# Two hybrid token-mixing layers, a gated mixer block and sixteen-expert routing

A Trainium2 kernel in Tile, and a series of changes to it. Each change is traced through the code, then its result is given.

The kernel carries x of 256 rows by 1024 columns in SBUF through two layers, a second mixer block and a 16-expert feed-forward, then normalises and stores it. Working tiles come from an arena of one-slot tags: `get` takes a tag from a free list, `put` appends it again, and in the expert phase the free tags become weight buffers in `K.rg`. `moe_route` picks 32 tokens per expert, builds one-hot matrices and gathers token columns by matmul into `xsT`, for experts 0 to 7 at once and for experts 8 to 15 in `rest()` at e = 1. Each expert streams its weights through `ring` on the SyncE queue, with TensorE accumulating in 32-partition slices of PSUM banks and the outputs added back into x by VectorE. Tracked tile dependencies order the engines, and a slot is handed on only after every accessor of its tile.

## The inputs

The reference program's inputs, by name, type and shape:

~~~text
x: float32 [1, 256, 1024]
norm1_g: float32 [2, 1024]
w_in: float32 [2, 1024, 7680]
attn_q_norm_g: float32 [2, 64]
attn_k_norm_g: float32 [2, 64]
attn_sinks: float32 [2, 8]
w_attn_o: float32 [2, 512, 1024]
rwkv_shift_mu: float32 [2, 1792]
rwkv_w0: float32 [2, 512]
rwkv_w2: float32 [2, 64, 512]
rwkv_a0: float32 [2, 512]
rwkv_a2: float32 [2, 64, 512]
rwkv_g2: float32 [2, 128, 512]
rwkv_k_k: float32 [2, 512]
rwkv_k_a: float32 [2, 512]
rwkv_r_k: float32 [2, 8, 64]
rwkv_lnx_g: float32 [2, 512]
rwkv_lnx_b: float32 [2, 512]
w_rwkv_o: float32 [2, 512, 1024]
w_ret_o: float32 [2, 512, 1024]
w_out: float32 [2, 1024, 1024]
norm2_g: float32 [2, 1024]
w_ffn_gate: float32 [2, 1024, 2816]
w_ffn_up: float32 [2, 1024, 2816]
w_ffn_down: float32 [2, 2816, 1024]
c_2: float32 [1, 1024]
w_ada_2: float32 [1, 1024, 6144]
b_ada_2: float32 [1, 6144]
g_mix_2: float32 [1, 1024]
w_in_2: float32 [1, 1024, 3600]
b_in_2: float32 [1, 3600]
conv_qk_w_2: float32 [1, 3, 1024]
conv_qk_b_2: float32 [1, 1024]
mlstm_norm_g_2: float32 [1, 512]
conv_hy_w_2: float32 [1, 3, 1536]
conv_hy_b_2: float32 [1, 1536]
hy_w1_2: float32 [1, 33, 64]
hy_b1_2: float32 [1, 64]
hy_w2_2: float32 [1, 64, 64]
hy_b2_2: float32 [1, 64]
hy_w3_2: float32 [1, 64, 2048]
hy_freq_2: float32 [1, 64]
hy_deltas_2: float32 [1, 2048]
hy_bias_2: float32 [1, 2, 512]
hyena_norm_g_2: float32 [1, 512]
w_out_2: float32 [1, 1024, 1024]
g_ffn_2: float32 [1, 1024]
w_router_2: float32 [1, 1024, 16]
w_gate_2: float32 [1, 16, 1024, 2048]
w_up_2: float32 [1, 16, 1024, 2048]
w_down_2: float32 [1, 16, 2048, 1024]
g_final_2: float32 [1024]
~~~

## The kernel

This version passes the check below. Parts that the changes do not touch are left out, as marked.

~~~python
import math
from contextlib import ExitStack
import concourse.bass as bass
import concourse.tile as tile
from concourse import mybir
from concourse._compat import with_exitstack
F32 = mybir.dt.float32
F32R = mybir.dt.float32r
I32 = mybir.dt.int32
AF = mybir.ActivationFunctionType
ALU = mybir.AluOpType
PSUM = bass.MemoryType.PSUM
MUL, ADD, SUB, MAX, MIN = ALU.mult, ALU.add, ALU.subtract, ALU.max, ALU.min
P = 128
T = 256
D = 1024
DEPTH = 2
DFF = 2816
EXP_NEG_HALF = math.exp(-0.5)
NEG_BIG = -1.0e30
class Cols:
    def __init__(self):
        self.off, self.n = {}, 0
    def add(self, name, width):
        self.off[name] = (self.n, width)
        self.n += width
    def __getitem__(self, name):
        return self.off[name]
def const_cols():
    c = Cols()
    for name, w in (("ident", 128), ("ones", 128), ("gmask", 4)):
        c.add(name, w)
    return c
def const1_cols():
    c = Cols()
    for name, w in (
        ("bones", 128), ("hsel", 64), ("hselT", 256), ("mra", 128), ("lvl", 320), ("m1", 64),
        ("i64", 64), ("scanm", 256), ("cos", 256), ("sin", 256), ("perm", 128), ("band", 256),
    ):
        c.add(name, w)
    return c
def layer_cols():
    c = Cols()
    for name, w in (
        ("n1", 8), ("n2", 8), ("mu", 14), ("w0", 4), ("a0", 4), ("kk", 4), ("ka", 4), ("rk", 4),
        ("lg", 4), ("lb", 4), ("qg", 1), ("kg", 1), ("sink", 8),
    ):
        c.add(name, w)
    return c
def block2_cols():
    c = Cols()
    for name, w in (
        ("gmix", 8), ("gffn", 8), ("c", 8), ("negt", 2), ("hy", 3), ("bg", 1), ("bhx", 12), ("chw", 36), ("chb", 12),
        ("bqk", 8), ("cqw", 24), ("cqb", 8), ("mng", 4), ("hng", 4), ("bo", 4), ("bada", 48),
    ):
        c.add(name, w)
    return c
def const2_cols():
    c = Cols()
    for name, w in (("triu", 128), ("tril", 128), ("mtriu", 128), ("mtril", 128), ("gsel", 128), ("gselT", 512), ("iota", 32)):
        c.add(name, w)
    return c
CC = const_cols()
C1 = const1_cols()
LC = layer_cols()
BC = block2_cols()
C2 = const2_cols()
class Arena:
    late = False
    def join(self, o):
        self.free += o.free
        self.of.update(o.of)
    def __init__(self, pool, n, pre="a"):
        self.pool, self.free, self.of, self.cnt, self.pre = pool, [f"{pre}{i}" for i in range(n)], {}, 0, pre
        self.low = n
    def get(self, shape=(P, 2, 256), dt=F32):
        tag = self.free.pop(-1 if self.late else 0)
        self.low = min(self.low, len(self.free))
        self.cnt += 1
        t = self.pool.tile(list(shape), dt, tag=tag, name=f"{self.pre}t{self.cnt}")
        self.of[id(t)] = (t, tag)
        return t
    def put(self, *ts):
        for t in ts:
            _, tag = self.of.pop(id(t))
            self.free.append(tag)
class Core:
    def __init__(self, ctx, tc):
        self.ctx, self.tc, self.nc = ctx, tc, tc.nc
        self.n = 0
    def pool(self, name, bufs, ctx=None, **kw):
        return (ctx or self.ctx).enter_context(self.tc.tile_pool(name=name, bufs=bufs, reuse_waits="tile", **kw))
    def nm(self, s):
        self.n += 1
        return f"{s}{self.n}"
    def ps(self, shape, tag="mx", n="ps"):
        return getattr(self, tag).tile([P] + list(shape), F32, tag=tag, name=self.nm(n))
    def st(self, shape, tag, bufs=1, dt=F32):
        return self.sm.tile([P] + list(shape), dt, tag=tag, name=self.nm(tag), bufs=bufs)
    def k2(self, shape=(2, 256), dt=F32):
        return self.st(shape, "k2", 2, dt)
    def mm(self, out, lhsT, rhs, start, stop, **kw):
        self.nc.tensor.matmul(out, lhsT, rhs, start=start, stop=stop, skip_group_check=True, **kw)
    def tr(self, out, in_):
        n = in_.shape[0]
        self.nc.tensor.transpose(out, in_, self.ident[0:n, 0:n])
    def act(self, out, in_, f, **kw):
        self.nc.scalar.activation(out, in_, f, **kw)
    def cp(self, out, in_):
        self.nc.scalar.copy(out, in_)
    def vcp(self, out, in_):
        self.nc.vector.tensor_copy(out, in_)
    def tt(self, out, a, b, op):
        self.nc.vector.tensor_tensor(out, a, b, op)
    def ts(self, out, a, s1, s2, op0, op1=None):
        if op1 is None:
            self.nc.vector.tensor_scalar(out, a, s1, None, op0=op0)
        else:
            self.nc.vector.tensor_scalar(out, a, s1, s2, op0=op0, op1=op1)
    def stt(self, out, a, s, b, op0, op1):
        self.nc.vector.scalar_tensor_tensor(out, a, s, b, op0=op0, op1=op1)
    def split(self, hi, lo, src):
        self.cp(hi, src)
        self.tt(lo, src, hi.bitcast(F32), SUB)
    def rsqrt_cols(self, out, x, t, h):
        v = self.nc.vector
        n = x.shape[-1]
        v.tensor_scalar(t.bitcast(I32), x.bitcast(I32), 1, None, op0=ALU.logical_shift_right)
        v.tensor_scalar(out.bitcast(I32), t.bitcast(I32), -1.0, float(0x5F3759DF), op0=MUL, op1=ADD)
        self.ts(h, x, -0.5, None, MUL)
        for _ in range(3):
            for i in range(n):
                c = slice(i, i + 1)
                self.stt(t[:, c], out[:, c], out[:, c], h[:, c], MUL, MUL)
            self.stt(out, t, 1.5, out, ADD, MUL)
    def rsqrt(self, out, x, t):
        v = self.nc.vector
        v.tensor_scalar(t.bitcast(I32), x.bitcast(I32), 1, None, op0=ALU.logical_shift_right)
        v.tensor_scalar(out.bitcast(I32), t.bitcast(I32), -1.0, float(0x5F3759DF), op0=MUL, op1=ADD)
        for _ in range(3):
            self.tt(t, out, out, MUL)
            self.stt(t, t, -0.5, x, MUL, MUL)
            self.stt(out, t, 1.5, out, ADD, MUL)
    def group_rstd(self, sqs, sel, scale, eps, clamp=None, tag="mx"):
        ps = self.ps([64], tag, "ss")
        for n, (b, s) in enumerate(sqs):
            for g in range(4):
                self.mm(ps[32 * g:32 * g + 32, :], sel[:, b * 32:b * 32 + 32], s[:, 64 * g:64 * g + 64],
                        n == 0, n == len(sqs) - 1)
        x, t, r = (self.st([64], tag + n, 2) for n in ("gx", "gt", "gr"))
        if clamp is None:
            self.ts(x[:], ps[:], scale, eps, MUL, ADD)
        else:
            self.ts(x[:], ps[:], clamp, None, MAX)
        self.rsqrt(r[:], x[:], t[:])
        ex = self.st([4, 64], tag + "gex", 2)
        self.tt(ex[:], r[:].unsqueeze(1).to_broadcast([P, 4, 64]),
                self.c("gmask").unsqueeze(2).to_broadcast([P, 4, 64]), MUL)
        return ex
    def group_bc(self, out, ex, selT, b):
        self.mm(out, selT[:, b * 128:b * 128 + 128], ex[:].rearrange("p a b -> p (a b)"), True, True)
    def wload(self, src, a):
        raw = self.rawp.tile([P, 1024], F32, tag="raw", name=self.nm("raw"))
        n = 1
        for s in src.shape[1:]:
            n *= s
        self.nc.sync.dma_start(raw[:, :n].rearrange("p (a b) -> p a b", a=a), src)
        return self.wsplit(raw, n)
    def wsplit(self, raw, n=1024):
        hi = self.whp.tile([P, 1024], F32R, tag="whi", name=self.nm("whi"))
        lo = self.whp.tile([P, 1024], F32R, tag="wlo", name=self.nm("wlo"))
        self.split(hi[:, :n], lo[:, :n], raw[:, :n])
        return hi, lo
    def cols(self, w, c0, ncol=256):
        return lambda h: self.wload(w[:, 4 * h:4 * h + 4, c0:c0 + ncol], 4)
    def proj_cm(self, load, H, ncol=256):
        nb = ncol // 128
        ps = self.ps([2, 256], "pj", "pj")
        first = True
        for h in range(2):
            w = load(h)
            for b in range(nb):
                for k4 in range(4):
                    k = h * 4 + k4
                    sl = slice(k4 * ncol + b * 128, k4 * ncol + b * 128 + 128)
                    for i, (wi, hj) in enumerate(((0, 0), (0, 1), (1, 0))):
                        self.mm(ps[:, b, :], w[wi][:, sl], H[hj][:, k, :], first, h == 1 and k4 == 3 and i == 2)
                        first = False
        return ps
    def proj_tm(self, load, H):
        ps = self.ps([2, 256], "pj", "pj")
        for h in range(2):
            self.tm_half(load(h), H, h, ps)
        return ps
    def tm_half(self, w, H, h, ps):
        for i in range(2):
            for k4 in range(4):
                k = h * 4 + k4
                for n, (wi, hj) in enumerate(((0, 0), (0, 1), (1, 0))):
                    self.mm(ps[:, i, :], H[hj][:, k, i * 128:i * 128 + 128], w[wi][:, k4 * 256:k4 * 256 + 256],
                            h == 0 and i == 0 and k4 == 0 and n == 0, h == 1 and k4 == 3 and n == 2)
    def ring(self, src, a):
        col = []
        slot = self.rg.pop(0)
        self.rg.append(slot)
        for pool, tag, w in slot:
            c = 512 * len(col)
            t = pool.tile([P, w], F32, tag=tag, name=self.nm("ring"))
            if w == 2048 or a == 1:
                s = src if w == 2048 else src[:, :, c:c + w]
                self.nc.sync.dma_start(t[:].rearrange("p (a b) -> p a b", a=a), s)
            else:
                o = c % 1024
                self.nc.sync.dma_start(t[:], src[:, c // 1024, o:o + w])
            col += [t[:, o:o + 512] for o in range(0, w, 512)]
        return col
    def arena_ring(self, tags):
        f = [(self.A.pool, t, 512) for t in tags]
        self.rg += [f[n:n + 4] for n in range(0, len(f) - 3, 4)]
    def row_rstd(self, x, junk):
        ss, t, r, h2 = self.st([4], "ss", 2), self.st([2], "sst", 2), self.st([2], "ssr", 2), self.st([2], "ssh", 2)
        s2 = self.st([2], "ss2", 2)
        for i in range(2):
            for h in range(2):
                self.act(junk(i, h), x[:, i, h * 512:h * 512 + 512], AF.Square, accum_out=ss[:, 2 * i + h:2 * i + h + 1])
        sv = ss[:].rearrange("p (i h) -> p i h", i=2)
        self.tt(s2[:].unsqueeze(2), sv[:, :, 0:1], sv[:, :, 1:2], ADD)
        self.ts(s2[:], s2[:], 1.0 / D, 1e-6, MUL, ADD)
        self.rsqrt_cols(r[:], s2[:], t[:], h2[:])
        return r
    def norm_rows(self, x):
        xn = [[self.A.get((P, 512)) for _ in range(2)] for _ in range(2)]
        r = self.row_rstd(x, lambda i, h: xn[i][h][:])
        for h in range(2):
            for i in range(2):
                self.ts(xn[i][h][:], x[:, i, h * 512:h * 512 + 512], r[:, i:i + 1], None, MUL)
        return xn
    def norm_T(self, x, gain, bias=None, tag="mx"):
        xn = self.norm_rows(x)
        hi = self.hp.tile([P, 8, T], F32R, tag="hTh", name=self.nm("hTh"))
        lo = self.hp.tile([P, 8, T], F32R, tag="hTl", name=self.nm("hTl"))
        for k2 in range(4):
# ... lines 243 to 247 left out
            for kk in range(2):
                k = k2 * 2 + kk
                if bias is None:
                    self.act(hi[:, k, :], ps[:, kk, :], AF.Copy, scale=gain[:, k:k + 1])
                    self.stt(lo[:, k, :], ps[:, kk, :], gain[:, k:k + 1], hi[:, k, :].bitcast(F32), MUL, SUB)
                else:
                    tmp = self.st([256], "hb", 2)
                    self.ts(tmp[:], ps[:, kk, :], gain[:, k:k + 1], bias[:, k:k + 1], MUL, ADD)
                    self.split(hi[:, k, :], lo[:, k, :], tmp[:])
        self.A.put(*xn[0], *xn[1])
        return hi, lo
def fl(t):
    return t[:].rearrange("p a b -> p (a b)")
BC3 = lambda ap, n: ap.unsqueeze(1).to_broadcast([P, n, ap.shape[-1]])
def rwkv_unit(K, pv, wl, u, z, zw, lw, sg, tap):
    A, nc = K.R, K.nc
    zr, zk, zv = z
    lp = lambda n: K.lp(pv, n)[:, 2 * u:2 * u + 2]
    c8 = lambda t: t[:].rearrange("p b (c t) -> p (b c) t", c=4)
    cq = lambda t: t[:].rearrange("p b (m q t) -> p (b m) q t", m=2, q=2)
    hw = K.st([4], "hw", 2)
    K.ts(hw[:, 0:2], lp("w0"), 0.5, None, MUL)
    K.ts(hw[:, 2:4], lp("a0"), 0.5, None, MUL)
    ps, pa = K.ps([2, 256], "rx", n="lo"), K.ps([2, 256], "rx", n="la")
    for c in range(2):
        b = 2 * u + c
# ... lines 274 to 276 left out
    for c in range(2):
        K.act(ld[:, c, :], ps[:, c, :], AF.Tanh, scale=0.5, bias=hw[:, c:c + 1])
        K.act(tha[:, c, :], pa[:, c, :], AF.Tanh, scale=0.5, bias=hw[:, 2 + c:3 + c])
    K.ts(ld[:], ld[:], 1.0, -0.5 * EXP_NEG_HALF, ADD, MUL)
    cum = A.get()
    for c in range(2):
        nc.vector.tensor_tensor_scan(cum[:, c, :], K.c1("scanm"), ld[:, c, :], 0.0, op0=MUL, op1=ADD)
    A.put(ld)
    G = K.st([8, 65], "gpad", 2)
    nc.vector.memset(G[:, :, 0:1], 1.0)
    K.act(G[:, :, 1:65], c8(cum), AF.Exp)
    gi = A.get()
    K.act(gi[:], cum[:], AF.Exp, scale=-1.0)
    A.put(cum)
    kn, sq = A.get(), A.get()
    for c in range(2):
        K.act(sq[:, c, :], zk[:, c, :], AF.Square, scale=lp("kk")[:, c:c + 1])
    ex = K.group_rstd([(c, sq[:, c, :]) for c in range(2)], K.c1("hsel"), 1.0, 0.0, clamp=1e-24, tag="rx")
    A.put(sq)
# ... lines 296 to 307 left out
    KB, RA = K.st([4, 2, 128], "KB"), K.st([8, 128], "RA", 2)
# ... lines 309 to 322 left out
    SC = [[A.get((P, 4, 128)) for _ in range(2)] for _ in range(2)]
    X, Y = K.st([8, 64], "iX", 2), K.st([8, 64], "iY")
# ... lines 325 to 334 left out
    VW = [A.get((P, 2, 4, 64)) for _ in range(2)]
# ... lines 336 to 342 left out
    KT = [A.get((P, 3, 128)) for _ in range(2)]
# ... lines 344 to 352 left out
    for lv in range(5):
# ... lines 354 to 362 left out
        if lv < 4:
            Y = K.st([8, 64], "iY")
# ... lines 365 to 373 left out
    S = None
    for c in range(4):
        m, q = c // 2, c % 2
        br = half(1 - q)
        if S is None:
            U = mv[br, m]
        else:
            Ut = K.st([4, 64], "uu", 2)
            U = Ut[br]
# ... lines 383 to 397 left out
        if c < 3:
# ... lines 399 to 410 left out
            S = Sn
# ... lines 412 to 444 left out
def rotate(K, t):
    ps = K.ps([2, 256], n="sw")
    for c in range(2):
        K.mm(ps[:, c, :], K.c1("perm"), t[:, c, :], True, True)
    K.tt(t[:], t[:], BC3(K.c1("cos"), 2), MUL)
    tm = K.k2()
    K.tt(tm[:], ps[:], BC3(K.c1("sin"), 2), MUL)
    K.tt(t[:], t[:], tm[:], ADD)
# ... lines 453 to 552 left out
def layer(K, l, x, W, tap, mid, low, side):
    A, nc = K.A, K.nc
    pv = K.pvp.tile([P, LC.n], F32, tag="pv", name=K.nm("pv"))
    nc.sync.dma_start(pv[:], W["lpar"][l])
    wl = K.pvp.tile([P, 1024], F32, tag="wl", name=K.nm("wl"))
# ... lines 558 to 561 left out
    H = K.norm_T(x, K.lp(pv, "n1"))
# ... lines 563 to 566 left out
    def shifted(c0, blk):
        dst = K.R.get()
        ps = K.proj_cm(cols(c0), H)
        for c in range(2):
            d, g = dst[:, c, :], blk + c
            K.act(d, ps[:, c, :], AF.Copy, scale=m1[:, g:g + 1])
            K.stt(d[:, 1:256], ps[:, c, 0:255], mu[:, g:g + 1], d[:, 1:256], MUL, ADD)
        return dst
# ... lines 575 to 587 left out
    def plain(c0):
        d = A.get()
        K.cp(d[:], K.proj_cm(cols(c0), H)[:])
        return d
    def silu2(c0):
        g = A.get()
        ps = K.proj_cm(cols(c0), H)
        K.act(g[:], ps[:], AF.Tanh, scale=0.5)
        K.stt(g[:], g[:], 1.0, ps[:], ADD, MUL)
        return g
# ... lines 598 to 604 left out
    def qload(u):
        def load(h):
            raw = K.rawp.tile([P, 1024], F32, tag="raw", name=K.nm("raw"))
            rv = raw[:].rearrange("p (k h c d) -> p k h c d", k=4, h=2, c=2)
            for c in range(2):
                for hh in range(2):
                    nc.sync.dma_start(rv[:, :, hh, c, :], wq[:, 4 * h:4 * h + 4, c, 2 * u + hh, :])
            return K.wsplit(raw)
        return load
# ... lines 614 to 622 left out
    for br, wn in ((2, "w_ret_o"), (0, "w_attn_o"), (1, "w_rwkv_o")):
# ... lines 624 to 634 left out
        for s in range(4):
            wsrc = W[wn][l][:, s * 256:s * 256 + 256]
            if br == 0:
                raw = K.rawp.tile([P, 1024], F32, tag="raw", name=K.nm("raw"))
# ... lines 639 to 662 left out
    M = (K.hp.tile([P, 8, T], F32R, tag="hTh", name=K.nm("mTh")),
         K.hp.tile([P, 8, T], F32R, tag="hTl", name=K.nm("mTl")))
# ... lines 665 to 681 left out
    NF = DFF // 256
    def down(f, h):
        for c in range(2):
            w = K.wload(wd[:, 2 * f + c:2 * f + c + 1, :], 1)
            for i in range(2):
                for n in range(2):
                    for q, (wi, hj) in enumerate(((0, 0), (0, 1), (1, 0))):
                        K.mm(acc[2 * i + n][:], h[hj][:, c, i * 128:i * 128 + 128],
                             w[wi][:, n * 512:n * 512 + 512], f == 0 and c == 0 and q == 0,
                             f == NF - 1 and c == 1 and q == 2)
# ... lines 692 to 713 left out
def ada_steps(K, W, mc):
    nc = K.nc
    wa = W["w_ada"].rearrange("(k p) n -> p k n", p=P)
    for n in range(12):
        acc = K.adp.tile([P, 512], F32, tag="aac", name=K.nm("aac"), bufs=2)
        for k in range(8):
            raw = K.adp.tile([P, 512], F32, tag="ara", name=K.nm("ara"), bufs=3)
# ... lines 721 to 733 left out
def row_bc(K, mc, m, out, tag):
    for h in range(2):
        ps = K.ps([512], tag, "mr")
        for q in range(4):
            k = 8 * m + 4 * h + q
            K.mm(ps[:, q * 128:q * 128 + 128], mc[:, k:k + 1].to_broadcast([P, P]), K.ident, True, True)
        K.cp(out[h], ps[:])
# ... lines 741 to 753 left out
def hyena_spectra(K, W, out):
# ... lines 755 to 771 left out
    F = [K.R.get((P, 4, 128)) for _ in range(2)]
# ... lines 773 to 776 left out
    for o in range(2):
# ... lines 778 to 796 left out
        def product(lhs, rhs):
            ps = K.ps([512], tag="rx", n="sp")
            for tt in range(2):
                K.mm(ps[:], lhs(tt), rhs[tt][:], tt == 0, tt == 1)
            return ps
        yield
        Q = []
# ... lines 804 to 809 left out
        R = []
# ... lines 811 to 817 left out
    yield
def conv3(K, ps, dst, bias, w, cb):
    u = K.st([258], "cu", 3)
    K.nc.gpsimd.memset(u[:, 0:1], 0.0)
    K.nc.gpsimd.memset(u[:, 257:258], 0.0)
    K.act(u[:, 1:257], ps, AF.Identity, bias=bias)
    K.act(dst, u[:, 1:257], AF.Identity, bias=cb, scale=w(1))
    K.stt(dst, u[:, 0:256], w(0), dst, MUL, ADD)
    K.stt(dst, u[:, 2:258], w(2), dst, MUL, ADD)
def mlstm(K, q, k, vx, sgo, gT, tap):
# ... lines 828 to 858 left out
    M = K.st([3, 384], "mrow")
# ... lines 860 to 881 left out
    for h in range(4):
        E = K.ps([2, 256], "ac", "E")
        K.mm(E[:], K.c("ident")[0:4, h:h + 1].to_broadcast([4, P]), nM[0:4].rearrange("p d t -> p (d t)"), True, True)
        S = K.ps([2, 256], "ac", "S")
# ... lines 886 to 945 left out
def hyena_conv(K, u, spec, F):
    A = K.A
# ... lines 948 to 963 left out
def mixer2(K, x, W, mc, gt1, spectra, steps, route, tap):
# ... lines 965 to 968 left out
    H = K.norm_T(x, sv, mc[:, 0:8])
    for _ in steps:
        pass
    F = spectra[2]
# ... lines 973 to 1014 left out
    for g, nm in ((2, "z"), (0, "x1"), (1, "x2")):
        hyo[nm] = []
        for s in range(2):
            t = A.get()
            ps = K.proj_cm(cols(2064 + g * 512 + s * 256), H)
            for c in range(2):
                blk = g * 4 + 2 * s + c
                conv3(K, ps[:, c, :], t[:, c, :], p2("bhx")[:, blk:blk + 1],
                      lambda j: p2("chw")[:, j * 12 + blk:j * 12 + blk + 1], p2("chb")[:, blk:blk + 1])
            hyo[nm].append(t)
    tok = {}
    for nm in ("z", "x1"):
        tok[nm] = [A.get((P, 512)) for _ in range(2)]
        for i in range(2):
            ps = K.ps([512], "rx", n="zt")
            for b in range(4):
                K.tr(ps[:, b * 128:b * 128 + 128], hyo[nm][b // 2][:, b % 2, i * 128:i * 128 + 128])
            K.cp(tok[nm][i][:], ps[:])
        A.put(*hyo[nm])
    CI = [A.get(), A.get()]
    for i in range(2):
        nc.sync.dma_start(fl(CI[i]), W["dfti"][:, i * 512:i * 512 + 512])
    Y = hyena_conv(K, tok["z"], spectra[0], F)
# ... lines 1038 to 1044 left out
    A.put(*tok["x1"], *Y)
    A.late = True
    Y = hyena_conv(K, z1, spectra[1], F)
    A.put(*z1, *spectra[1], *F)
    ym = []
    sqs = []
    for b2 in range(2):
# ... lines 1052 to 1057 left out
        K.tt(z2[:], ps[:], hyo["x2"][b2][:], MUL)
        K.act(sq[:], z2[:], AF.Square)
        ym.append(z2)
        sqs.append(sq)
    A.put(*hyo["x2"], *CI, *Y)
    ex = K.group_rstd([(b, sqs[b // 2][:, b % 2, :]) for b in range(4)], K.c2("gsel"), 1.0 / 128, 1e-6, tag="rx")
# ... lines 1064 to 1071 left out
    M = (K.hp.tile([P, 8, T], F32R, tag="hTh", name=K.nm("mTh")),
         K.hp.tile([P, 8, T], F32R, tag="hTl", name=K.nm("mTl")))
    for s, y in ((2, ym[0]), (3, ym[1]), (0, yx[0]), (1, yx[1])):
        K.split(M[0][:, 2 * s:2 * s + 2, :], M[1][:, 2 * s:2 * s + 2, :], y[:])
    A.put(*ym, *yx)
    wo = W["w_out2"].rearrange("(k p) n -> p k n", p=P)
    pso = [K.ps([2, 256], t, "wo") for t in ("pj", "pj", "ac", "ac")]
    for h in range(2):
        for s in range(4):
            K.tm_half(K.cols(wo, s * 256)(h), M, h, pso[s])
    for s in range(4):
        tm = A.get()
        K.tt(tm[:], pso[s][:], BC3(gt1[s // 2][:, (s % 2) * 256:(s % 2) * 256 + 256], 2), MUL)
        xs = x[:, :, s * 256:s * 256 + 256]
        K.tt(xs, xs, tm[:], ADD)
        A.put(tm)
        route.add(s)
    tap("x2_mid", fl(x))
class Router:
    def __init__(self, K, x, W, mc):
        self.K, self.x = K, x
        self.sv = K.pp.tile([P, 8], F32, tag="sv2", name="sv2")
        K.stt(self.sv[:], mc[:, 32:40], 1.0, K.p2("gffn"), ADD, MUL)
        self.sb = mc[:, 24:32]
        wr, self.wsv = K.st([8, 16], "wr"), K.st([8, 16], "wsv")
        K.nc.sync.dma_start(wr[:], W["w_router"].rearrange("(k p) n -> p k n", p=P))
        K.tt(self.wsv[:], wr[:], self.sv[:].unsqueeze(2).to_broadcast([P, 8, 16]), MUL)
        ps = K.ps([16], "rx", "lb")
        for k in range(8):
            K.mm(ps[:], self.sb[:, k:k + 1].to_broadcast([P, P]), wr[:, k, :], k == 0, k == 7)
        self.lb = K.st([16], "lbs")
        K.cp(self.lb[:], ps[:])
        self.ss = K.st([2, 4], "rss")
        self.lg = None
    def add(self, s):
        K = self.K
        if self.lg is None:
            self.lg = K.ps([2, 16], "rx", "lg")
        xT, junk = K.A.get(), K.A.get()
        ps = K.ps([2, 256], n="tp")
        for kk in range(2):
            k = 2 * s + kk
            for i in range(2):
                K.tr(ps[:, kk, i * 128:i * 128 + 128], self.x[:, i, k * 128:k * 128 + 128])
        K.cp(xT[:], ps[:])
        for i in range(2):
            K.act(junk[:, i, :], self.x[:, i, s * 256:s * 256 + 256], AF.Square, accum_out=self.ss[:, i, s:s + 1])
        for i in range(2):
            for kk in range(2):
                K.mm(self.lg[:, i, :], xT[:, kk, i * 128:i * 128 + 128], self.wsv[:, 2 * s + kk, :],
                     s == 0 and i == 0 and kk == 0, s == 3 and kk == 1)
        K.A.put(xT, junk)
    def logits(self):
        K = self.K
        s2, t, r, h2 = K.st([2], "rs2"), K.st([2], "rst"), K.st([2], "rsr"), K.st([2], "rsh")
        K.nc.vector.tensor_reduce(s2[:], self.ss[:], axis=mybir.AxisListType.X, op=ADD)
        K.ts(s2[:], s2[:], 1.0 / D, 1e-6, MUL, ADD)
        K.rsqrt_cols(r[:], s2[:], t[:], h2[:])
        lg = K.st([2, 16], "lgs")
        for i in range(2):
            K.stt(lg[:, i, :], self.lg[:, i, :], r[:, i:i + 1], self.lb[:], MUL, ADD)
        return r, lg
def moe_route(K, x, W, route, tap):
    A, nc = K.A, K.nc
    sv, sb = route.sv, route.sb
    io = K.st([32], "iota")
    nc.sync.dma_start(io[:], W["cst2"][:, C2["iota"][0]:C2["iota"][0] + 32])
    rs, lg = route.logits()
    af, m, s = K.st([2, 16], "aff"), K.st([2], "am"), K.st([2], "as")
    nc.vector.tensor_reduce(m[:], lg[:], axis=mybir.AxisListType.X, op=MAX, negate=True)
    for i in range(2):
        K.act(af[:, i, :], lg[:, i, :], AF.Exp, bias=m[:, i:i + 1], accum_out=s[:, i:i + 1])
    nc.vector.reciprocal(s[:], s[:])
    K.tt(af[:], af[:], s[:].unsqueeze(2).to_broadcast([P, 2, 16]), MUL)
    ps = K.ps([256], n="aT")
    for i in range(2):
        K.tr(ps[0:16, i * 128:i * 128 + 128], af[:, i, :])
    aT, wk, sel, cs = (K.st([256], n) for n in ("lw", "sg", "sk", "cs"))
    K.cp(aT[0:16, :], ps[0:16, :])
    m8 = K.st([8], "m8")
    cur = aT
    for r in range(4):
        nc.vector.max(out=m8[0:16, :], in_=cur[0:16, :])
        nc.vector.match_replace(out=wk[0:16, :], in_to_replace=m8[0:16, :], in_values=cur[0:16, :], imm_value=-1.0)
        cur = wk
    K.ts(sel[0:16, :], wk[0:16, :], 0.0, None, ALU.is_lt)
    nc.vector.memset(aT[0:16, :], 1.0)
    nc.vector.tensor_tensor_scan(cs[0:16, :], aT[0:16, :], sel[0:16, :], 0.0, op0=MUL, op1=ADD)
    K.tt(cs[0:16, :], cs[0:16, :], sel[0:16, :], MUL)
    ps = K.ps([2, 16], n="sT")
    for i in range(2):
        K.tr(ps[:, i, :], cs[0:16, i * 128:i * 128 + 128])
    si = K.st([2, 16], "si")
    K.cp(si[:], ps[:])
    xh, xl = ([[A.get((P, 512), F32R) for _ in range(2)] for _ in range(2)] for _ in range(2))
    for h in range(2):
        for i in range(2):
            t = A.get((P, 512))
            nc.gpsimd.tensor_scalar(t[:], x[:, i, h * 512:h * 512 + 512], rs[:, i:i + 1], None, op0=MUL)
            K.cp(xh[i][h][:], t[:])
            nc.gpsimd.tensor_tensor(xl[i][h][:], t[:], xh[i][h][:].bitcast(F32), op=SUB)
            A.put(t)
    one = [[A.get((P, 8, 32), F32R) for _ in range(2)] for _ in range(2)]
    xsT = [K.mp.tile([P, 8, 8, 32], F32, tag=f"xsT{g}", name=f"xsT{g}") for g in range(2)]
    og = K.mp.tile([P, 2, 16, 32], F32, tag="og", name="og")
    def gather(g, pool, tag):
        for i in range(2):
            K.tt(one[g][i][:], si[:, i, 8 * g:8 * g + 8].unsqueeze(2).to_broadcast([P, 8, 32]), BC3(io[:], 8), ALU.is_equal)
        for k in range(8):
            ps = pool.tile([P, 8, 32], F32, tag=tag, name=K.nm("xs"))
            for i in range(2):
                for n, xp in enumerate((xh, xl)):
                    K.mm(ps[:], xp[i][k // 4][:, (k % 4) * 128:(k % 4) * 128 + 128], one[g][i][:], i == 0 and n == 0,
                         i == 1 and n == 1)
            if k % 2:
                K.act(xsT[g][:, k], ps[:], AF.Identity, scale=sv[:, k:k + 1], bias=sb[:, k:k + 1])
            else:
                K.ts(xsT[g][:, k], ps[:], sv[:, k:k + 1], sb[:, k:k + 1], MUL, ADD)
        for i in range(2):
            K.tt(og[:, i, 8 * g:8 * g + 8], one[g][i][:].bitcast(F32),
                 af[:, i, 8 * g:8 * g + 8].unsqueeze(2).to_broadcast([P, 8, 32]), MUL)
    gather(0, K.ac, "ac")
    def rest():
        gather(1, K.et, "et")
        free = len(A.free)
        for t in (xh, xl, one):
            A.put(*t[0], *t[1])
        return A.free[free:]
    return xsT, og, rest
def moe(K, x, W, xsT, og, rest, gt2, mc, gfin, tap):
    nc = K.nc
    wgs, wus, wds = W["w_gate"], W["w_up"], W["w_down"]
    for e in range(16):
        if e == 1:
            K.arena_ring(rest())
        if e == 4:
            for h in range(2):
                nc.sync.dma_start(gfin[h][:], W["gfin"][:, h * 512:h * 512 + 512].to_broadcast([P, 512]))
        pg = K.eg.tile([P, 512], F32, tag="eg", name=K.nm("eg"))
        pu = K.eg.tile([P, 512], F32, tag="eg", name=K.nm("eu"))
        for ps, w in ((pg, wgs), (pu, wus)):
            wv = w[e].rearrange("(k p) n -> p k n", p=P)
            for k in range(8):
                raw = K.ring(wv[:, k:k + 1, :], 1)
                for j in range(4):
                    K.mm(ps[32 * j:32 * j + 32, :], xsT[e // 8][:, k, e % 8, :], raw[j], k == 0, k == 7)
        if e == 0:
            row_bc(K, mc, 5, [g[:] for g in gt2], "eo")
        th = K.es.tile([P, 512], F32, tag="eth", name=K.nm("eth"), bufs=1)
        K.act(th[:], pg[:], AF.Tanh, scale=0.5)
        K.stt(th[:], th[:], 1.0, pg[:], ADD, MUL)
        K.stt(th[:], th[:], 0.5, pu[:], MUL, MUL)
        pt = K.et.tile([P, 4, 128], F32, tag="et", name=K.nm("et"))
        for b in range(4):
            K.tr(pt[:, b, :], th[:, b * 128:b * 128 + 128])
        hT = K.es.tile([P, 4, 128], F32, tag="ehT", name=K.nm("ehT"), bufs=1)
        K.cp(hT[:], pt[:])
        pt = K.et.tile([P, 2, 128], F32, tag="et", name=K.nm("et"))
        for i in range(2):
            g4 = K.es.tile([P, 4, 32], F32, tag="eg4", name=K.nm("eg4"))
            nc.gpsimd.tensor_copy(g4[:], og[:, i, e, :].unsqueeze(1).to_broadcast([P, 4, 32]))
            K.tr(pt[:, i, :], g4[:].rearrange("p a b -> p (a b)"))
        sc = K.es.tile([P, 2, 128], F32, tag="esc", name=K.nm("esc"))
        K.cp(sc[:], pt[:])
        wv = wds[e].rearrange("(j b p) n -> p b j n", j=4, b=4)
        pd = [K.ed.tile([P, 512], F32, tag="ed", name=K.nm("ed")) for _ in range(2)]
        for b in range(4):
            raws = [K.ring(wv[:, b, 2 * j2:2 * j2 + 2, :], 2) for j2 in range(2)]
            for n in range(2):
                for j in range(4):
                    K.mm(pd[n][32 * j:32 * j + 32, :], hT[:, b, 32 * j:32 * j + 32],
                         raws[j // 2][2 * (j % 2) + n], b == 0, b == 3)
        y = K.es.tile([P, 2, 512], F32, tag="ey", name=K.nm("ey"), bufs=1)
        for n in range(2):
            K.tt(y[:, n, :], pd[n][:], gt2[n][:], MUL)
        for n in range(2):
            for i in range(2):
                ps = K.eo.tile([P, 512], F32, tag="eo", name=K.nm("eo"))
                K.mm(ps[:], sc[:, i, :], y[:, n, :], True, True)
                xs = x[:, i, n * 512:n * 512 + 512]
                K.tt(xs, xs, ps[:], ADD)
def finish(K, x, junk, gfin, out):
    nc = K.nc
    xs = lambda i, h: x[:, i, h * 512:h * 512 + 512]
    r = K.row_rstd(x, lambda i, h: junk[h][:])
    ov = out[0].rearrange("(i p) d -> p i d", p=P)
    for i in range(2):
        for h in range(2):
            K.stt(xs(i, h), xs(i, h), r[:, i:i + 1], gfin[h][:], MUL, MUL)
            nc.sync.dma_start(ov[:, i, h * 512:h * 512 + 512], xs(i, h))
NA1 = 18
NR1 = 16
NA2 = 30
NRING = 3
NRING2 = 2
NRAW = 4
NWH = 3
def model(tc, W, out, taps=None):
    with ExitStack() as ctx:
        K = Core(ctx, tc)
        nc = tc.nc
        taps = taps or {}
        def tap(n, v):
            if n in taps:
                nc.sync.dma_start(taps[n], v)
        cpl = K.pool("const", 1)
        K.pp = cpl
        cst = cpl.tile([P, CC.n], F32, tag="cst", name="cst")
        x = cpl.tile([P, 2, D], F32, tag="x", name="x")
        p2 = cpl.tile([P, BC.n], F32, tag="p2", name="p2")
        nc.sync.dma_start(x[:], W["x"][0].rearrange("(i p) d -> p i d", p=P))
        nc.sync.dma_start(cst[:], W["cst"])
        nc.sync.dma_start(p2[:], W["p2"])
        col = lambda t, C: (lambda n: t[:, C[n][0]:C[n][0] + C[n][1]])
        K.c, K.p2 = col(cst, CC), col(p2, BC)
        K.lp = lambda pv, n: col(pv, LC)(n)
        K.ident = K.c("ident")
        K.dec = W["dec"]
        pc = ctx.enter_context(ExitStack())
        K.pj, K.mx, K.rx, K.ac = (K.pool(n, 2, pc, space=PSUM) for n in ("pj", "mx", "rx", "ac"))
        mc = cpl.tile([P, 48], F32, tag="mc", name="mc")
        K.hp, K.rawp, K.whp = K.pool("hp", 1), K.pool("rawp", NRAW), K.pool("whp", NWH)
        ap = K.pool("arena", 1)
        K.A, K.R = Arena(ap, NA1), Arena(ap, NR1, "r")
        with ExitStack() as c1:
            K.sm = K.pool("sm", 1, c1)
            K.pvp = K.pool("pvp", 1, c1)
            K.adp = K.pool("adp", 1, c1)
            ct1 = K.st([C1.n], "cst1")
            nc.sync.dma_start(ct1[:], W["cst1"])
            K.c1 = col(ct1, C1)
            ada = ada_steps(K, W, mc)
            spectra = []
            steps = hyena_spectra(K, W, spectra)
            layer(K, 0, x, W, tap, lambda: next(ada), lambda: None, lambda: next(ada))
            layer(K, 1, x, W, tap, lambda: next(steps), lambda: next(steps), lambda: next(ada))
            next(ada)
        K.A.join(K.R)
        K.R = K.A
        rg = K.pool("rg", 1, side="right")
        with ExitStack() as c1:
            rt = K.sm = K.pool("rt", 1, c1)
            route = Router(K, x, W, mc)
            with ExitStack() as c2:
                K.sm = K.pool("sm2", 1, c2)
                ct2 = K.st([C2.n], "cst2")
                nc.sync.dma_start(ct2[:], W["cst2"])
                K.c2 = col(ct2, C2)
                gt1 = [K.A.get((P, 512)) for _ in range(2)]
                row_bc(K, mc, 2, [g[:] for g in gt1], "mx")
                mixer2(K, x, W, mc, gt1, spectra, steps, route, tap)
                K.A.put(*gt1)
            K.sm = rt
            K.mp = K.pool("mp", 1, side="right")
            xsT, og, rest = moe_route(K, x, W, route, tap)
        pc.close()
        with ExitStack() as c3:
            K.eg, K.et, K.ed, K.eo = (K.pool(n, 2, c3, space=PSUM) for n in ("eg", "et", "ed", "eo"))
            K.sm, K.es = K.pool("sm4", 1, c3), K.pool("es", 2, c3)
            rg2 = K.pool("rg2", 1, c3)
            gt2, gfin = ([K.A.get((P, 512)) for _ in range(2)] for _ in range(2))
            h = [(K.rawp, "raw", 1024)] * NRAW + [(K.whp, t, 1024) for t in ("whi", "wlo")] * NWH
            K.rg = [[(rg, f"rg{n}", 2048)] for n in range(NRING)]
            K.rg += [h[n:n + 2] for n in range(0, len(h) - 1, 2)] + [[(K.hp, t, 2048)] for t in ("hTh", "hTl")]
            K.arena_ring(K.A.free)
            K.rg += [[(rg2, f"rg{n}", 2048)] for n in range(NRING2)]
            moe(K, x, W, xsT, og, rest, gt2, mc, gfin, tap)
            finish(K, x, gt2, gfin, out)
def const_array():
    import numpy as np
    a, a1 = np.zeros((P, CC.n), np.float32), np.zeros((P, C1.n), np.float32)
    def put(name, v):
        t, c = (a, CC) if name in CC.off else (a1, C1)
        o, w = c[name]
        t[:, o:o + w] = np.asarray(v, np.float64).reshape(P, w).astype(np.float32)
# ... lines 1347 to 1349 left out
    put("ones", np.ones((P, P)))
    hs, hT = np.zeros((P, 2, 32)), np.zeros((P, 2, P))
    for b in range(2):
        for q in range(2):
# ... lines 1354 to 1389 left out
    def cols(name, v):
        o, w = LC[name]
        a[:, :, o:o + w] = np.asarray(v).reshape(DEPTH, w, P).transpose(0, 2, 1)
# ... lines 1393 to 1442 left out
    def cols(name, v):
        o, w = BC[name]
        a[:, o:o + w] = np.asarray(v).reshape(w, P).T
# ... lines 1446 to 1484 left out
def kernel(**inputs):
# ... lines 1486 to 1491 left out
    for n, a in host.items():
        feed[f"in_{n}_dram"] = a
        W[n] = nc.dram_tensor(f"in_{n}_dram", a.shape, mybir.dt.from_np(a.dtype), kind="ExternalInput").ap()
    out = nc.dram_tensor("out_0_dram", (1, T, D), F32, kind="ExternalOutput").ap()
# ... lines 1496 to 1500 left out
~~~

## The check

Each version is built for the chip and then run in the instruction-level simulator with its race detector on. The run must end, and the outputs must be finite and agree with the reference within bounds. A version can fail by a data race (a PSUM bank conflict among them), a semaphore race, a deadlock, NaN or inf, wrong values, a read of memory that it has not written, or a refusal by the build. The simulator fills memory that was never written with NaN and refuses most reads of bytes that still belong to an earlier tile. Tile gives a tile its slot at its first write; tiles of one tag take their slots in the order in which the code first writes them, while other ready work may be reordered; a deadlock over slots is found when the kernel is built.

## Change 1, to the kernel above

~~~diff
--- before.py
+++ after.py
@@ -74,7 +74,7 @@
         self.pool, self.free, self.of, self.cnt, self.pre = pool, [f"{pre}{i}" for i in range(n)], {}, 0, pre
         self.low = n
     def get(self, shape=(P, 2, 256), dt=F32):
-        tag = self.free.pop(-1 if self.late else 0)
+        tag = self.free.pop(-min(6, len(self.free)) if self.late else 0)
         self.low = min(self.low, len(self.free))
         self.cnt += 1
         t = self.pool.tile(list(shape), dt, tag=tag, name=f"{self.pre}t{self.cnt}")
@@ -1102,9 +1102,15 @@
         self.lb = K.st([16], "lbs")
         K.cp(self.lb[:], ps[:])
         self.ss = K.st([2, 4], "rss")
-        self.lg = None
+        self.lg, self.xp = None, []
+    def split(self, s):
+        hi, lo = self.K.A.get(dt=F32R), self.K.A.get(dt=F32R)
+        self.K.split(hi[:], lo[:], self.x[:, :, s * 256:s * 256 + 256])
+        self.xp.append((hi, lo))
     def add(self, s):
         K = self.K
+        if s:
+            self.split(s - 1)
         if self.lg is None:
             self.lg = K.ps([2, 16], "rx", "lg")
         xT, junk = K.A.get(), K.A.get()
@@ -1163,30 +1169,28 @@
         K.tr(ps[:, i, :], cs[0:16, i * 128:i * 128 + 128])
     si = K.st([2, 16], "si")
     K.cp(si[:], ps[:])
-    xh, xl = ([[A.get((P, 512), F32R) for _ in range(2)] for _ in range(2)] for _ in range(2))
-    for h in range(2):
-        for i in range(2):
-            t = A.get((P, 512))
-            nc.gpsimd.tensor_scalar(t[:], x[:, i, h * 512:h * 512 + 512], rs[:, i:i + 1], None, op0=MUL)
-            K.cp(xh[i][h][:], t[:])
-            nc.gpsimd.tensor_tensor(xl[i][h][:], t[:], xh[i][h][:].bitcast(F32), op=SUB)
-            A.put(t)
+    route.split(3)
+    xp = route.xp
     one = [[A.get((P, 8, 32), F32R) for _ in range(2)] for _ in range(2)]
     xsT = [K.mp.tile([P, 8, 8, 32], F32, tag=f"xsT{g}", name=f"xsT{g}") for g in range(2)]
     og = K.mp.tile([P, 2, 16, 32], F32, tag="og", name="og")
     def gather(g, pool, tag):
         for i in range(2):
             K.tt(one[g][i][:], si[:, i, 8 * g:8 * g + 8].unsqueeze(2).to_broadcast([P, 8, 32]), BC3(io[:], 8), ALU.is_equal)
+        ps = pool.tile([P, 8, 32], F32, tag=tag, name=K.nm("rg"))
+        for i in range(2):
+            K.mm(ps[:], rs[:, i:i + 1].to_broadcast([P, P]), one[g][i][:].bitcast(F32), i == 0, i == 1)
+        rg = A.get((P, 8, 32))
+        K.cp(rg[:], ps[:])
         for k in range(8):
             ps = pool.tile([P, 8, 32], F32, tag=tag, name=K.nm("xs"))
             for i in range(2):
-                for n, xp in enumerate((xh, xl)):
-                    K.mm(ps[:], xp[i][k // 4][:, (k % 4) * 128:(k % 4) * 128 + 128], one[g][i][:], i == 0 and n == 0,
+                for n, xs in enumerate(xp[k // 2]):
+                    K.mm(ps[:], xs[:, i, (k % 2) * 128:(k % 2) * 128 + 128], one[g][i][:], i == 0 and n == 0,
                          i == 1 and n == 1)
-            if k % 2:
-                K.act(xsT[g][:, k], ps[:], AF.Identity, scale=sv[:, k:k + 1], bias=sb[:, k:k + 1])
-            else:
-                K.ts(xsT[g][:, k], ps[:], sv[:, k:k + 1], sb[:, k:k + 1], MUL, ADD)
+            K.tt(xsT[g][:, k], ps[:], rg[:], MUL)
+            K.act(xsT[g][:, k], xsT[g][:, k], AF.Identity, scale=sv[:, k:k + 1], bias=sb[:, k:k + 1])
+        A.put(rg)
         for i in range(2):
             K.tt(og[:, i, 8 * g:8 * g + 8], one[g][i][:].bitcast(F32),
                  af[:, i, 8 * g:8 * g + 8].unsqueeze(2).to_broadcast([P, 8, 32]), MUL)
@@ -1194,8 +1198,8 @@
     def rest():
         gather(1, K.et, "et")
         free = len(A.free)
-        for t in (xh, xl, one):
-            A.put(*t[0], *t[1])
+        for t in xp + one:
+            A.put(*t)
         return A.free[free:]
     return xsT, og, rest
 def moe(K, x, W, xsT, og, rest, gt2, mc, gfin, tap):
~~~

The change moves the hi/lo split of x, now unnormalised, into Router.split, applies rs after the gather through a matmul-built tile rg, and makes late Arena.get calls pop the sixth tag from the end. Two things are to be checked: whether rs is still validly readable when rest() runs gather(1) after rt closes, and whether rg's tag, taken there beside K.rg, yields no slot cycle.

rs is the `rsr` tile that `logits` takes from `rt`. `rt` closes with c1, and `sm4` and `es` then open over its bytes. Padded to 32 bytes in order of creation, rs starts at byte 1312; `sm4` takes 320 bytes and `th` covers 320 to 2367. A tile's bytes pass on after all its accessors, so `th` of e = 0 waits for gather(1)'s `K.mm(ps[:], rs[:, i:i + 1].to_broadcast([P, P]), ...)`.

That ps is the third tile of `et`, which has two slots: both `pt` of e = 0 come first. The first `pt` is written by a transpose that reads `th`. So `th` waits for rs, rs for the matmul, the matmul for an `et` slot, and that slot for `th`. pg and pu keep both `eg` slots, the down projection keeps `rg0`, and xp and one[1] keep the tags that e = 1's ring tiles want.

rg's popped tag closes no second circle. Its earlier ring tile serves e = 0's up matmuls, which need nothing of gather(1); its own first write stands inside the stalled gather. The build deadlocks.

Verdict: it deadlocks.

Result: the version deadlocked.

~~~text
DeadlockException: Deadlock detected!
Tile ring2154_15404 (needed by I-15405, InstDMACopy from kernel.py::214) is waiting for a slot of tag 'r5' of pool 'arena' (bufs=1); all of that tag's slots are held by at241_14719.
Tile ring2155_15406 (needed by I-15407, InstDMACopy from kernel.py::214) is waiting for a slot of tag 'a4' of pool 'arena' (bufs=1); all of that tag's slots are held by at242_14720.
Tile ring2156_15408 (needed by I-15409, InstDMACopy from kernel.py::214) is waiting for a slot of tag 'r15' of pool 'arena' (bufs=1); all of that tag's slots are held by at246_14740.
Tile ring2157_15410 (needed by I-15411, InstDMACopy from kernel.py::214) is waiting for a slot of tag 'r10' of pool 'arena' (bufs=1); all of that tag's slots are held by at247_14741.
[cut]
~~~

## Change 2, to the kernel above

~~~diff
--- before.py
+++ after.py
@@ -74,7 +74,7 @@
         self.pool, self.free, self.of, self.cnt, self.pre = pool, [f"{pre}{i}" for i in range(n)], {}, 0, pre
         self.low = n
     def get(self, shape=(P, 2, 256), dt=F32):
-        tag = self.free.pop(-1 if self.late else 0)
+        tag = self.free.pop(-min(6, len(self.free)) if self.late else 0)
         self.low = min(self.low, len(self.free))
         self.cnt += 1
         t = self.pool.tile(list(shape), dt, tag=tag, name=f"{self.pre}t{self.cnt}")
~~~

Once A.late is set, Arena.get takes the sixth tag from the end of its free list, or the first when fewer than six remain, instead of the last. Two things are to be checked: whether every late pop yields a tag that no live tile holds, and whether the new order of tag reuse through mixer2, moe_route and arena_ring leaves no cycle of slot waits.

`get` removes a tag from `free` and records it in `of`; only `put` appends it again. With n tags free the index is -6 for n of six or more and -n below, so it names an entry whenever one is free, and an entry of `free` belongs to no tile in `of`. A tag's slot is sized for its largest tile, so any position serves any shape.

Each tag has one slot, and each `put` that can be followed here stands after the last line that uses its tile: tm after `K.tt(xs, xs, tm[:], ADD)`, xT and junk at the end of `add`, t after the subtraction into xl. Whichever tag is popped, the new tile waits only for accessors earlier in the code. The last gets, gt2 and gfin, precede `K.arena_ring(K.A.free)`, so no get competes with the ring.

xh, xl and one keep 12 tags until gather(1) is written out, then form three groups of four. gather(1) needs `et` slots behind e = 0's and no tile of those groups. Its reads of si, io and af after `rt` closes write one[1] and og, which need no `es` tile. No circle forms.

Verdict: it passes the check.

Result: the version passed the check.

## Change 3, on top of change 2

~~~diff
--- before.py
+++ after.py
@@ -1102,9 +1102,15 @@
         self.lb = K.st([16], "lbs")
         K.cp(self.lb[:], ps[:])
         self.ss = K.st([2, 4], "rss")
-        self.lg = None
+        self.lg, self.xp = None, []
+    def split(self, s):
+        hi, lo = self.K.A.get(dt=F32R), self.K.A.get(dt=F32R)
+        self.K.split(hi[:], lo[:], self.x[:, :, s * 256:s * 256 + 256])
+        self.xp.append((hi, lo))
     def add(self, s):
         K = self.K
+        if s:
+            self.split(s - 1)
         if self.lg is None:
             self.lg = K.ps([2, 16], "rx", "lg")
         xT, junk = K.A.get(), K.A.get()
@@ -1163,39 +1169,40 @@
         K.tr(ps[:, i, :], cs[0:16, i * 128:i * 128 + 128])
     si = K.st([2, 16], "si")
     K.cp(si[:], ps[:])
-    xh, xl = ([[A.get((P, 512), F32R) for _ in range(2)] for _ in range(2)] for _ in range(2))
-    for h in range(2):
-        for i in range(2):
-            t = A.get((P, 512))
-            nc.gpsimd.tensor_scalar(t[:], x[:, i, h * 512:h * 512 + 512], rs[:, i:i + 1], None, op0=MUL)
-            K.cp(xh[i][h][:], t[:])
-            nc.gpsimd.tensor_tensor(xl[i][h][:], t[:], xh[i][h][:].bitcast(F32), op=SUB)
-            A.put(t)
+    route.split(3)
+    xp = route.xp
     one = [[A.get((P, 8, 32), F32R) for _ in range(2)] for _ in range(2)]
     xsT = [K.mp.tile([P, 8, 8, 32], F32, tag=f"xsT{g}", name=f"xsT{g}") for g in range(2)]
     og = K.mp.tile([P, 2, 16, 32], F32, tag="og", name="og")
-    def gather(g, pool, tag):
+    rg = [A.get((P, 8, 32)) for _ in range(2)]
+    def places(g):
         for i in range(2):
             K.tt(one[g][i][:], si[:, i, 8 * g:8 * g + 8].unsqueeze(2).to_broadcast([P, 8, 32]), BC3(io[:], 8), ALU.is_equal)
+        ps = K.ps([8, 32], "ac", "rg")
+        for i in range(2):
+            K.mm(ps[:], rs[:, i:i + 1].to_broadcast([P, P]), one[g][i][:].bitcast(F32), i == 0, i == 1)
+        K.cp(rg[g][:], ps[:])
+    def gather(g, pool, tag):
         for k in range(8):
             ps = pool.tile([P, 8, 32], F32, tag=tag, name=K.nm("xs"))
             for i in range(2):
-                for n, xp in enumerate((xh, xl)):
-                    K.mm(ps[:], xp[i][k // 4][:, (k % 4) * 128:(k % 4) * 128 + 128], one[g][i][:], i == 0 and n == 0,
+                for n, xs in enumerate(xp[k // 2]):
+                    K.mm(ps[:], xs[:, i, (k % 2) * 128:(k % 2) * 128 + 128], one[g][i][:], i == 0 and n == 0,
                          i == 1 and n == 1)
-            if k % 2:
-                K.act(xsT[g][:, k], ps[:], AF.Identity, scale=sv[:, k:k + 1], bias=sb[:, k:k + 1])
-            else:
-                K.ts(xsT[g][:, k], ps[:], sv[:, k:k + 1], sb[:, k:k + 1], MUL, ADD)
+            K.tt(xsT[g][:, k], ps[:], rg[g][:], MUL)
+            K.act(xsT[g][:, k], xsT[g][:, k], AF.Identity, scale=sv[:, k:k + 1], bias=sb[:, k:k + 1])
+    places(0)
+    gather(0, K.ac, "ac")
+    places(1)
+    for g in range(2):
         for i in range(2):
             K.tt(og[:, i, 8 * g:8 * g + 8], one[g][i][:].bitcast(F32),
                  af[:, i, 8 * g:8 * g + 8].unsqueeze(2).to_broadcast([P, 8, 32]), MUL)
-    gather(0, K.ac, "ac")
     def rest():
         gather(1, K.et, "et")
         free = len(A.free)
-        for t in (xh, xl, one):
-            A.put(*t[0], *t[1])
+        for t in xp + one + [rg]:
+            A.put(*t)
         return A.free[free:]
     return xsT, og, rest
 def moe(K, x, W, xsT, og, rest, gt2, mc, gfin, tap):
~~~

The change splits unnormalised x in Router.split, builds one and the row scales rg for both groups in places, and computes og before rest() is called. Two things are to be checked: whether xp, one and rg keep their arena slots until gather(1) has read them, and whether xp[k // 2] times rg gives the normalised columns of block k for every k.

`xp` collects four (hi, lo) pairs, `one` has four tiles and `rg` two: 14 tags popped and kept in `of`. Their only `put` is the loop in `rest()`, after `gather(1, K.et, "et")`. Before that the only arena tags the ring receives are those of `K.A.free`, which lacks them. The ring tiles given twelve of them afterwards wait at most for gather(1)'s matmuls and products, which need no such tile. gather(1) reads xp, one, rg, sv and sb; sv and sb lie in the constant pool. si, rs and af are read in `places` and the og loop, all before `rt` closes.

`split(s)` copies x columns 256s to 256s + 255 after `K.tt(xs, xs, tm[:], ADD)` made the mixer's last change to them. Block k starts at column 128k, which is pair k // 2 at offset (k % 2) * 128, so all eight blocks are covered once.

The running count in cs gives each selected token its own rank and zero to the others, so a column of `one` names one token, as before the change. The matmul with rs broadcast over 128 columns puts that token's rs on every partition. Product with rg gives rs times x, then `AF.Identity` applies sv and sb.

Verdict: it passes the check.

Result: the version passed the check.

## Change 4, to the kernel above

~~~diff
--- before.py
+++ after.py
@@ -1253,11 +1253,21 @@
 def finish(K, x, junk, gfin, out):
     nc = K.nc
     xs = lambda i, h: x[:, i, h * 512:h * 512 + 512]
-    r = K.row_rstd(x, lambda i, h: junk[h][:])
+    ss, s2, t, r, h2 = K.st([2, 2], "ss"), K.st([2], "ss2"), K.st([2], "sst"), K.st([2], "ssr"), K.st([2], "ssh")
+    for h in range(2):
+        for i in range(2):
+            K.act(junk[h][:], xs(i, h), AF.Square, accum_out=ss[:, i, h:h + 1])
+            nc.gpsimd.tensor_tensor(xs(i, h), xs(i, h), gfin[h][:], op=MUL)
+    nc.vector.tensor_reduce(s2[:], ss[:], axis=mybir.AxisListType.X, op=ADD)
+    K.ts(s2[:], s2[:], 1.0 / D, 1e-6, MUL, ADD)
+    K.rsqrt_cols(r[:], s2[:], t[:], h2[:])
     ov = out[0].rearrange("(i p) d -> p i d", p=P)
     for i in range(2):
         for h in range(2):
-            K.stt(xs(i, h), xs(i, h), r[:, i:i + 1], gfin[h][:], MUL, MUL)
+            if h:
+                K.act(xs(i, h), xs(i, h), AF.Copy, scale=r[:, i:i + 1])
+            else:
+                K.ts(xs(i, h), xs(i, h), r[:, i:i + 1], None, MUL)
             nc.sync.dma_start(ov[:, i, h * 512:h * 512 + 512], xs(i, h))
 NA1 = 18
 NR1 = 16
~~~

The change has finish multiply x by gfin in place on GpSimd while the sums of squares are taken, then scale by r on ScalarE or VectorE. Two things are to be checked: whether each Square reads its part of x before the in-place product overwrites it, and whether ss, s2 and r hold the same per-row values that row_rstd gave.

x consists of four parts xs(i, h) of 512 columns. For each part the loop issues a Square on ScalarE that reads it, then `nc.gpsimd.tensor_tensor(xs(i, h), xs(i, h), gfin[h][:], op=MUL)`, which overwrites it. The engines differ, but the write after read on one tile is a tracked dependency, so the product waits for the Square to complete. The other three Squares read other parts. junk is gt2, last needed by expert 15's `K.tt(y[:, n, :], pd[n][:], gt2[n][:], MUL)`, and gfin was loaded at e == 4. Both product operands are in SBUF.

ss[:, i, h] receives the sum over half h of row set i, and `tensor_reduce` along X adds the two halves into s2[:, i]. `row_rstd` kept the same sums at 2 * i + h and added the same pair. The 1.0 / D scale, the 1e-6 and `rsqrt_cols` are unchanged, so r is unchanged.

The last loop multiplies each part once by r, on VectorE for h = 0 and on ScalarE for h = 1, and the store follows by dependency. Each element leaves as x times gfin times r.

Verdict: it passes the check.

Result: the version passed the check.

## Change 5, on top of change 3

~~~diff
--- before.py
+++ after.py
@@ -204,14 +204,12 @@
         slot = self.rg.pop(0)
         self.rg.append(slot)
         for pool, tag, w in slot:
-            c = 512 * len(col)
+            c, m = 512 * len(col), 2048 // a
             t = pool.tile([P, w], F32, tag=tag, name=self.nm("ring"))
-            if w == 2048 or a == 1:
-                s = src if w == 2048 else src[:, :, c:c + w]
-                self.nc.sync.dma_start(t[:].rearrange("p (a b) -> p a b", a=a), s)
+            if w >= m:
+                self.nc.sync.dma_start(t[:].rearrange("p (a b) -> p a b", b=m), src[:, c // m:(c + w) // m, :])
             else:
-                o = c % 1024
-                self.nc.sync.dma_start(t[:], src[:, c // 1024, o:o + w])
+                self.nc.sync.dma_start(t[:], src[:, c // m, c % m:c % m + w])
             col += [t[:, o:o + 512] for o in range(0, w, 512)]
         return col
     def arena_ring(self, tags):
@@ -1242,16 +1240,13 @@
         K.cp(sc[:], pt[:])
         wv = wds[e].rearrange("(j b p) n -> p b j n", j=4, b=4)
         pd = [K.ed.tile([P, 512], F32, tag="ed", name=K.nm("ed")) for _ in range(2)]
-        for b in range(4):
-            raws = [K.ring(wv[:, b, 2 * j2:2 * j2 + 2, :], 2) for j2 in range(2)]
-            for n in range(2):
-                for j in range(4):
-                    K.mm(pd[n][32 * j:32 * j + 32, :], hT[:, b, 32 * j:32 * j + 32],
-                         raws[j // 2][2 * (j % 2) + n], b == 0, b == 3)
         y = K.es.tile([P, 2, 512], F32, tag="ey", name=K.nm("ey"), bufs=1)
         for n in range(2):
+            for b in range(4):
+                raw = K.ring(wv[:, b, :, n * 512:n * 512 + 512], 4)
+                for j in range(4):
+                    K.mm(pd[n][32 * j:32 * j + 32, :], hT[:, b, 32 * j:32 * j + 32], raw[j], b == 0, b == 3)
             K.tt(y[:, n, :], pd[n][:], gt2[n][:], MUL)
-        for n in range(2):
             for i in range(2):
                 ps = K.eo.tile([P, 512], F32, tag="eo", name=K.nm("eo"))
                 K.mm(ps[:], sc[:, i, :], y[:, n, :], True, True)
@@ -1260,7 +1255,14 @@
 def finish(K, x, junk, gfin, out):
     nc = K.nc
     xs = lambda i, h: x[:, i, h * 512:h * 512 + 512]
-    r = K.row_rstd(x, lambda i, h: junk[h][:])
+    ss, s2, t, r, h2 = K.st([2, 2], "ss"), K.st([2], "ss2"), K.st([2], "sst"), K.st([2], "ssr"), K.st([2], "ssh")
+    for h in range(2):
+        for i in range(2):
+            K.act(junk[h][:], xs(i, h), AF.Square, accum_out=ss[:, i, h:h + 1])
+            nc.gpsimd.tensor_tensor(xs(i, h), xs(i, h), gfin[h][:], op=MUL)
+    nc.vector.tensor_reduce(s2[:], ss[:], axis=mybir.AxisListType.X, op=ADD)
+    K.ts(s2[:], s2[:], 1.0 / D, 1e-6, MUL, ADD)
+    K.rsqrt_cols(r[:], s2[:], t[:], h2[:])
     ov = out[0].rearrange("(i p) d -> p i d", p=P)
     for i in range(2):
         for h in range(2):
~~~

The change generalises ring's slicing, runs the down projection one output half at a time with a = 4, and has finish multiply x by gfin on GpSimd during the sums of squares. Two things are to be checked: whether raw[j] holds the rows of wds that pair with hT's block b and expert slice j, and whether every output element carries gfin and r exactly once.

wv is arranged "p b j n", so `wv[:, b, :, n * 512:n * 512 + 512]` is [P, 4, 512] with j as its rows. With a = 4, m is 512, and every tile width reaches `w >= m`: a 2048 tile takes rows 0:4, the 1024 tiles 0:2 and 2:4, the 512 tiles one row each. raw[j] is therefore row block j, b and columns of half n, the block that `raws[j // 2][2 * (j % 2) + n]` named. It meets `hT[:, b, 32 * j:32 * j + 32]` once for each of b = 0 to 3. The down projection holds.

In finish, the first loop replaces every xs(i, h) with x * gfin on GpSimd, after the Square has read plain x. ss, s2 and r are right. The second loop still contains `K.stt(xs(i, h), xs(i, h), r[:, i:i + 1], gfin[h][:], MUL, MUL)`, whose operands are the already multiplied xs, r and gfin.

The product stored is x * gfin * r * gfin. r enters once and gfin twice, in all four parts, and no line divides it out. Every column whose gfin is not 1 or 0 comes out wrong by the factor gfin.

Verdict: it gives wrong values.

Result: the version gave wrong values.

~~~text
output 0 (1, 256, 1024): relative error 7.006e+00 (under 2e-2 is asked for); farthest at (0, 250, 570): -592.51806640625 for -74.09468078613281
~~~

## Change 6, on top of change 3

~~~diff
--- before.py
+++ after.py
@@ -204,14 +204,12 @@
         slot = self.rg.pop(0)
         self.rg.append(slot)
         for pool, tag, w in slot:
-            c = 512 * len(col)
+            c, m = 512 * len(col), 2048 // a
             t = pool.tile([P, w], F32, tag=tag, name=self.nm("ring"))
-            if w == 2048 or a == 1:
-                s = src if w == 2048 else src[:, :, c:c + w]
-                self.nc.sync.dma_start(t[:].rearrange("p (a b) -> p a b", a=a), s)
+            if w >= m:
+                self.nc.sync.dma_start(t[:].rearrange("p (a b) -> p a b", b=m), src[:, c // m:(c + w) // m, :])
             else:
-                o = c % 1024
-                self.nc.sync.dma_start(t[:], src[:, c // 1024, o:o + w])
+                self.nc.sync.dma_start(t[:], src[:, c // m, c % m:c % m + w])
             col += [t[:, o:o + 512] for o in range(0, w, 512)]
         return col
     def arena_ring(self, tags):
@@ -1242,16 +1240,13 @@
         K.cp(sc[:], pt[:])
         wv = wds[e].rearrange("(j b p) n -> p b j n", j=4, b=4)
         pd = [K.ed.tile([P, 512], F32, tag="ed", name=K.nm("ed")) for _ in range(2)]
-        for b in range(4):
-            raws = [K.ring(wv[:, b, 2 * j2:2 * j2 + 2, :], 2) for j2 in range(2)]
-            for n in range(2):
-                for j in range(4):
-                    K.mm(pd[n][32 * j:32 * j + 32, :], hT[:, b, 32 * j:32 * j + 32],
-                         raws[j // 2][2 * (j % 2) + n], b == 0, b == 3)
         y = K.es.tile([P, 2, 512], F32, tag="ey", name=K.nm("ey"), bufs=1)
         for n in range(2):
+            for b in range(4):
+                raw = K.ring(wv[:, b, :, n * 512:n * 512 + 512], 4)
+                for j in range(4):
+                    K.mm(pd[n][32 * j:32 * j + 32, :], hT[:, b, 32 * j:32 * j + 32], raw[j], b == 0, b == 3)
             K.tt(y[:, n, :], pd[n][:], gt2[n][:], MUL)
-        for n in range(2):
             for i in range(2):
                 ps = K.eo.tile([P, 512], F32, tag="eo", name=K.nm("eo"))
                 K.mm(ps[:], sc[:, i, :], y[:, n, :], True, True)
~~~

The change generalises ring's slicing by m = 2048 // a and runs each expert's down projection, gating and scatter one output half n at a time. Two things are to be checked: whether raw[j] matches the weight block formerly read as raws[j // 2][2 * (j % 2) + n] for every tile width, and whether the interleaved uses of pd, y and eo leave no cycle of slot waits.

`wv[:, b, :, n * 512:n * 512 + 512]` has four rows j of 512 columns, and a = 4 gives m = 512. A 2048 tile loads rows 0:4, the 1024 tiles rows 0:2 and 2:4, the 512 tiles rows 0, 1, 2, 3, so raw[j] is always row j. The earlier expression chose ring j // 2, row j % 2 and half n: rows 2 * (j // 2) + j % 2 = j, the same block. Gate and up calls keep a = 1, where c and m = 2048 select the same columns of row 0.

pd takes both `ed` slots, written in the order pd[0], pd[1]. Each n runs 16 matmuls, one `K.tt` into y[:, n, :] and two `eo` tiles. An expert's third `eo` tile waits for its first one's addition into x, which needs y[:, 0, :], sc, x and an earlier `eo` slot, and nothing of n = 1. y[:, 1, :] is the other half of the single `ey` slot, and the next expert's y waits for these four matmuls. Every wait points to earlier code.

The four j groups of a bank lie in different quadrants. The Trainium skill's page on PSUM confines what a first matmul clears to its bank and quadrants, so they accumulate independently.

Verdict: it passes the check.

Result: the version passed the check.

## Change 7, on top of change 3

~~~diff
--- before.py
+++ after.py
@@ -204,14 +204,12 @@
         slot = self.rg.pop(0)
         self.rg.append(slot)
         for pool, tag, w in slot:
-            c = 512 * len(col)
+            c, m = 512 * len(col), 2048 // a
             t = pool.tile([P, w], F32, tag=tag, name=self.nm("ring"))
-            if w == 2048 or a == 1:
-                s = src if w == 2048 else src[:, :, c:c + w]
-                self.nc.sync.dma_start(t[:].rearrange("p (a b) -> p a b", a=a), s)
+            if w >= m:
+                self.nc.sync.dma_start(t[:].rearrange("p (a b) -> p a b", b=m), src[:, c // m:(c + w) // m, :])
             else:
-                o = c % 1024
-                self.nc.sync.dma_start(t[:], src[:, c // 1024, o:o + w])
+                self.nc.sync.dma_start(t[:], src[:, c // m, c % m:c % m + w])
             col += [t[:, o:o + 512] for o in range(0, w, 512)]
         return col
     def arena_ring(self, tags):
@@ -1260,11 +1258,21 @@
 def finish(K, x, junk, gfin, out):
     nc = K.nc
     xs = lambda i, h: x[:, i, h * 512:h * 512 + 512]
-    r = K.row_rstd(x, lambda i, h: junk[h][:])
+    ss, s2, t, r, h2 = K.st([2, 2], "ss"), K.st([2], "ss2"), K.st([2], "sst"), K.st([2], "ssr"), K.st([2], "ssh")
+    for h in range(2):
+        for i in range(2):
+            K.act(junk[h][:], xs(i, h), AF.Square, accum_out=ss[:, i, h:h + 1])
+            nc.gpsimd.tensor_tensor(xs(i, h), xs(i, h), gfin[h][:], op=MUL)
+    nc.vector.tensor_reduce(s2[:], ss[:], axis=mybir.AxisListType.X, op=ADD)
+    K.ts(s2[:], s2[:], 1.0 / D, 1e-6, MUL, ADD)
+    K.rsqrt_cols(r[:], s2[:], t[:], h2[:])
     ov = out[0].rearrange("(i p) d -> p i d", p=P)
     for i in range(2):
         for h in range(2):
-            K.stt(xs(i, h), xs(i, h), r[:, i:i + 1], gfin[h][:], MUL, MUL)
+            if h:
+                K.act(xs(i, h), xs(i, h), AF.Copy, scale=r[:, i:i + 1])
+            else:
+                K.ts(xs(i, h), xs(i, h), r[:, i:i + 1], None, MUL)
             nc.sync.dma_start(ov[:, i, h * 512:h * 512 + 512], xs(i, h))
 NA1 = 18
 NR1 = 16
~~~

The change rewrites ring's slicing around m = 2048 // a and has finish multiply x by gfin on GpSimd early, leaving only the scaling by r for ScalarE and VectorE. Two things are to be checked: whether ring fills col with the same columns for a of 1 and 2 at every tile width, and whether ss sums squares of x as it was before the gfin product.

`ring` is still called with a = 1 for gate and up and a = 2 for down. A slot is one tile of 2048, two of 1024 or four of 512, and c counts the columns already in col. With a = 1, m = 2048: the whole row goes into a 2048 tile, and narrower tiles take columns c to c + w - 1 of row 0. With a = 2, m = 1024: a 2048 tile takes both rows, the 1024 tiles rows c // 1024 = 0 and 1, and the 512 tiles (0, 0), (0, 512), (1, 0), (1, 512). col[q] is flat columns 512q onward for every width, and both sides of each transfer are [P, w // m, m] or [P, w].

In finish the Square of xs(i, h) stands before the GpSimd product on the same part, and the tracked write after read makes the product wait for it. The four parts are disjoint, so no Square sees a multiplied value.

ss[:, i, 0] and ss[:, i, 1] are reduced over X into s2[:, i], then scaled by 1.0 / D and passed to `rsqrt_cols`. The closing loop has one branch per h, each multiplying by r alone. gfin and r therefore enter every element once.

Verdict: it passes the check.

Result: the version passed the check.
